# A change to a kernel

A Trainium2 kernel in raw Bass. Each change is traced through the code before it is run; then its result is given, and at the end why.

## The inputs

From the reference program:

~~~python
D_MODEL = 2048
BATCH = 1
SEQ = 512
DEPTH = 1
HEAD_DIM = 64
N_HEADS_A = 16
N_HEADS_B = 16
N_KV_B = 2
REP_B = N_HEADS_B // N_KV_B
D_A = N_HEADS_A * HEAD_DIM
D_B = N_HEADS_B * HEAD_DIM
D_KV_B = N_KV_B * HEAD_DIM
D_MIX = D_A + D_B
IN_COLS = 3 * D_A + D_B + 2 * D_KV_B
N_ALIBI = N_HEADS_A + N_HEADS_B
DILATED_CFG = ((128, 1), (512, 4), (2048, 16))
SWA_WINDOW = 128
BLK = 128
D_FF = -(-(8 * D_MODEL) // (3 * 256)) * 256
EPS = 1e-6
kernel_name = "hybrid_dilated_swa_sink_alibi"
_drawn_inputs = setup_inputs
def setup_inputs(seed: int = 0) -> dict:
    key = jax.random.key(seed)
    ks = jax.random.split(key, 12)
    f32 = jnp.float32
    x = jax.random.normal(ks[0], (BATCH, SEQ, D_MODEL), f32)
    attn_norm = 1.0 + 0.05 * jax.random.normal(ks[1], (DEPTH, D_MODEL), f32)
    w_in = jax.random.normal(ks[2], (DEPTH, D_MODEL, IN_COLS), f32) * D_MODEL ** -0.5
    sinks = 0.5 * jax.random.normal(ks[3], (DEPTH, N_HEADS_B), f32)
    out_norm_a = 1.0 + 0.05 * jax.random.normal(ks[4], (DEPTH, D_A), f32)
    out_norm_b = 1.0 + 0.05 * jax.random.normal(ks[5], (DEPTH, D_B), f32)
    w_out = jax.random.normal(ks[6], (DEPTH, D_MIX, D_MODEL), f32) * D_MIX ** -0.5
    ffn_norm = 1.0 + 0.05 * jax.random.normal(ks[7], (DEPTH, D_MODEL), f32)
    w_gate = jax.random.normal(ks[8], (DEPTH, D_MODEL, D_FF), f32) * D_MODEL ** -0.5
    w_up = jax.random.normal(ks[9], (DEPTH, D_MODEL, D_FF), f32) * D_MODEL ** -0.5
    w_down = jax.random.normal(ks[10], (DEPTH, D_FF, D_MODEL), f32) * D_FF ** -0.5
    final_norm = 1.0 + 0.05 * jax.random.normal(ks[11], (D_MODEL,), f32)
    return {"x": x, "attn_norm": attn_norm, "w_in": w_in, "sinks": sinks,
            "out_norm_a": out_norm_a, "out_norm_b": out_norm_b, "w_out": w_out,
            "ffn_norm": ffn_norm, "w_gate": w_gate, "w_up": w_up, "w_down": w_down,
            "final_norm": final_norm}
def setup_inputs(seed=0):
    import zlib
    import numpy as np
    out = dict(_drawn_inputs(seed))
    spreads = {}
    factors = {}
    for name, (base, spread) in spreads.items():
        noise = np.random.default_rng([zlib.crc32(name.encode()), seed]).standard_normal(out[name].shape)
        drawn = base * np.exp(spread * noise) if base else spread * noise
        out[name] = __import__('jax').numpy.asarray(drawn.astype(out[name].dtype))
    for name, factor in factors.items():
        out[name] = (out[name] * factor).astype(out[name].dtype)
    return out
~~~

## The kernel

This version passes the check below. Parts that the changes do not touch are left out, as marked.

~~~python
import numpy as np
import concourse.bass as bass
from concourse import mybir
from concourse.alu_op_type import AluOpType as ALU
ACT = mybir.ActivationFunctionType
AX_X = mybir.AxisListType.X
F32 = mybir.dt.float32
F32R = mybir.dt.float32r
BYTES = 4
P = 128
SEQ = 512
D = 2048
DH = 64
HEADS = 16
D_A = HEADS * DH
D_KV = 2 * DH
IN_COLS = 3 * D_A + D_A + 2 * D_KV
FF = 5632
EPS = 1e-6
NT = SEQ // P
KD = D // P
NC = D // SEQ
PAIRS = HEADS // 2
RING = 4
AHEAD = RING - 1
UNIT = 512
# ... lines 27 to 30 left out
U_PAIR = 8
U_OUT = U_PAIR + 16 * PAIRS
U_DOWN = U_OUT + 64
TILES = FF // P
# ... lines 35 to 47 left out
LOOP_G = 6
BANK_Q, BANK_K, BANK_V = 0, 1, 4
BANK_S = (2, 3)
BANK_PT, BANK_O = 5, 7
# ... lines 52 to 59 stand in the diff
BOTH, CROSS, OTHER, SPREAD = 0, 1, 2, 3
SPREAD_T = 27
S_A = [(3, 2, 0, 0, 512, 768), (2, 3, 0, 0, 384, 384), (0, 3, 384, 0, 128, 0), (1, 2, 0, 0, 256, 128)]
S_B = [(0, 2, 0, 0, 128, 0), (1, 2, 128, 0, 256, 128), (2, 3, 0, 128, 256, 384), (3, 3, 256, 256, 256, 640)]
E_A = {b: (e, k0) for b, _, _, k0, _, e in S_A}
E_B = {b: (e, k0) for b, _, _, k0, _, e in S_B}
PT_A = [[(0, (0, 1, 2, 3), 0)], [(1, (1, 2, 3), 0), (3, (3,), 384)], [(2, (2, 3), 0)]]
# ... lines 67 to 74 stand in the diff
        size = int(np.prod(shape[1:])) * BYTES
        t = nc.alloc_sbuf_tensor_at(name, shape, dt, offset=place)
        if at is None:
            spot[0] = place + (size + 31) // 32 * 32
        assert place + size <= nc.sbuf_usable_end, name
        ends[name] = place + size
        return t
    ends = {}
    ident = sb("ident", [P, P])
    ones = sb("ones", [P, P])
    gains = sb("gains", [P, 2 * KD + 2 * PAIRS])
# ... lines 86 to 90 left out
    sums = sb("sums", [P, NT, NC])
    total = sb("total", [P, NT])
    mean = sb("mean", [P, 8])
    inv = sb("inv", [P, 8])
# ... lines 95 to 98 left out
    raw = sb("raw", [P, RING, UNIT])
    w_hi = sb("w_hi", [P, RING, UNIT], F32R)
    w_lo = sb("w_lo", [P, RING, UNIT], F32R)
    place_x = spot[0]
    h_hi = sb("h_hi", [P, KD, SEQ], F32R)
    place_y = spot[0]
    h_lo = sb("h_lo", [P, KD, SEQ], F32R)
    place_o = spot[0]
    o_t = sb("o_t", [P, 2 * PAIRS, SEQ])
    place_g = spot[0]
    act_hi = sb("act_hi", [P, 4, SEQ], F32R)
# ... lines 110 to 116 stand in the diff
    k_both = {"A": [sb(f"kA_both{h}", [P, SEQ], F32R) for h in range(2)], "B": [sb("kB_both", [P, SEQ], F32R)] * 2}
# ... lines 118 to 123 stand in the diff
    bias = sb("bias", [P, SEQ])
    probs = [sb(f"probs{i}", [P, 10 * P]) for i in range(2)]
    pt_hi = sb("pt_hi", [P, 2, SEQ], F32R)
    pt_lo = sb("pt_lo", [P, 2, SEQ], F32R)
    squares = sb("squares", [P, SEQ])
# ... lines 129 to 134 stand in the diff
    T_SIZE, RAW_SIZE, S_SIZE = 14336, 9216, 7168
    place_t1 = place_x + 8192
    place_raw1, place_raw0 = place_t1 + T_SIZE, place_t1 + T_SIZE + RAW_SIZE
    place_s = place_raw0 + RAW_SIZE
# ... lines 139 to 166 left out
    g_fin = sb("g_fin", [P, D], at=place_att)
    o_fin = sb("o_fin", [P, NC, SEQ], at=place_att + 8192)
    last_hi = sb("last_hi", [P, 12, SEQ], F32R, at=place_att + 16384)
    last_lo = sb("last_lo", [P, 12, SEQ], F32R, at=place_att + 40960)
    bank = [nc.alloc_psum_tensor(f"bank{i}", [P, 512], F32) for i in range(8)]
    def sem(name):
# ... lines 173 to 185 stand in the diff
    kb_hi_done, kb_lo_done = sem("kb_hi_done"), sem("kb_lo_done")
    vt_ready, va_hi_done, va_lo_done = sem("vt_ready"), sem("va_hi_done"), sem("va_lo_done")
    vbt_ready, vb_all_done = sem("vbt_ready"), sem("vb_all_done")
    vb_hi_done, vb_lo_done, zero_done = sem("vb_hi_done"), sem("vb_lo_done"), sem("zero_done")
    k_rest_zero = sem("k_rest_zero")
    s_ready, bias_done, low_done, sunk = sem("s_ready"), sem("bias_done"), sem("low_done"), sem("sunk")
    exp_done, sink_done, den_done, inv_den_done = sem("exp_done"), sem("sink_done"), sem("den_done"), sem("inv_den_done")
    p_ready, pt_ready, pt_hi_done, pt_lo_done = sem("p_ready"), sem("pt_ready"), sem("pt_hi_done"), sem("pt_lo_done")
    pv_done, o_low_done, o_sq_done, o_taken, sq_added = sem("pv_done"), sem("o_low_done"), sem("o_sq_done"), sem("o_taken"), sem("sq_added")
    ssq_ready, act_hi_done, act_lo_done = sem("ssq_ready"), sem("act_hi_done"), sem("act_lo_done")
    grp_ready, grp_taken, y_done = sem("grp_ready"), sem("grp_taken"), sem("y_done")
    gs_done, silu_done, act_done = sem("gs_done"), sem("silu_done"), sem("act_done")
    x_spilled = [sem(f"x_spilled{n}") for n in range(NC)]
    x_back = [sem(f"x_back{n}") for n in range(NC)]
    s_raw_done, s_sum_done, s_hi_done, s_lo_done = sem("s_raw_done"), sem("s_sum_done"), sem("s_hi_done"), sem("s_lo_done")
    t_loaded = [sem(f"t_loaded{r}") for r in range(RING_T)]
    t_sum_done, t_hi_done, t_lo_done, t_used = sem("t_sum_done"), sem("t_hi_done"), sem("t_lo_done"), sem("t_used")
    crossed_done, post_done = sem("crossed_done"), sem("post_done")
    gu_stored = [sem(f"gu_stored{r}") for r in range(2)]
    gu_loaded = [sem(f"gu_loaded{k}") for k in range(CHUNK)]
    neg_gain_done, sign_done = sem("neg_gain_done"), sem("sign_done")
# ... lines 207 to 225 stand in the diff
        if n == 0:
            return w_hi[:, k, :], w_lo[:, k, :]
        return last_hi[:, 4 * n + k - 4, :], last_lo[:, 4 * n + k - 4, :]
    def mix_act(k):
# ... lines 230 to 243 left out
    def double_loads(r, g, d):
        for dst, w in ((t_raw[r][:, 0:2, :, :], w_gate2), (t_raw[r][:, 7:9, :, :], w_up2)):
            yield (dst.rearrange("p j q c -> p (j q) c"),
                   w[512 * d:512 * (d + 1), bass.ds(g * P, P)].rearrange("(k p) c -> p k c", p=P))
    @block.sync
    def _(sp):
# ... lines 250 to 273 stand in the diff
                    load(U_OUT // 4 + 4 * g + n, k, w_out2[bass.ds(g * 512 + P * k, P), 512 * n:512 * (n + 1)])
        for n in range(NC):
            for k in range(8):
                load((U_OUT + 32 + 8 * n + k) // 4, k % 4, w_out2[D_A + P * k:D_A + P * (k + 1), 512 * n:512 * (n + 1)])
        def load_double(i, j):
# ... lines 279 to 281 left out
            sp.wait_ge(t_lo_done, 24 * i + j - 2)
            for dst, src in loads:
                sp.dma_start(dst, src).then_inc(t_loaded[r], 16)
        def store_gu(i, gj):
            dst = gu_mid[bass.ds(LOOP_G * i + gj, 1), :, :].rearrange("o p c -> p (o c)")
# ... lines 287 to 289 left out
        for dst, src in double_loads(2, 0, 2):
# ... lines 291 to 298 left out
        def load_gu(i, k):
            src = gu_mid[bass.ds(8 * i + k, 1), :, :].rearrange("o p c -> p (o c)")
# ... lines 301 to 347 left out
        for t in range(NT - 1):
            sp.wait_ge(scaled, t + 1)
            sp.dma_start(out2[P * t:P * (t + 1), :], x_res[:, t, :]).then_inc(stored, 16)
        sp.wait_ge(scaled, NT)
        sp.dma_start(out2[P * (NT - 1):SEQ, 0:D // 2], x_res[:, NT - 1, 0:D // 2]).then_inc(stored, 16)
        sp.wait_ge(stored, 16 * (NT + 1))
    @block.tensor
    def _(pe):
        def three(out_ap, st_hi, st_lo, mv_hi, mv_lo, start, stop):
# ... lines 357 to 369 stand in the diff
                b = mix_bank(n, q)
                for t in range(NT):
                    mm = nc.tensor.transpose(b[:, P * t:P * (t + 1)], x_mix[n][:, t, P * q:P * (q + 1)], ident[:, :])
                mm.then_inc(xt_ready, 1)
        def spread_r(wide, count, b):
            pe.wait_ge(wide_done, count)
            for t in range(NT):
                mm = nc.tensor.matmul(bank[b][:, P * t:P * (t + 1)], wide[:, t, :], ident[:, :], start=True, stop=True)
            mm.then_inc(rbc_ready, 1)
        def tall_unit(u4, j, b, hh, hl):
            pe.wait_ge(w_lo_done, 4 * u4 + j + 1)
            for k in range(4):
# ... lines 382 to 387 stand in the diff
            nc.tensor.matmul(b[:, :], ah[:, ts], w_hi[:, slot, :], start=first, stop=False, skip_group_check=True)
            nc.tensor.matmul(b[:, :], ah[:, ts], w_lo[:, slot, :], start=False, stop=False, skip_group_check=True)
            return nc.tensor.matmul(b[:, :], al[:, ts], w_hi[:, slot, :], start=False, stop=last, skip_group_check=True)
        def out_unit(g, s):
            n, k = s // 4, s % 4
            pe.wait_ge(w_lo_done, U_OUT + 16 * g + s + 1)
            if n == 0:
                pe.wait_ge(act_lo_done, 4 * g + k + 1)
            for t in range(NT):
# ... lines 397 to 400 left out
                mm = wide_products(t, bank[BANK_G[t]], act_hi[:, k, :], act_lo[:, k, :], k, k, k == 0, k == 3)
# ... lines 402 to 404 left out
        def mix_unit(n, k):
# ... lines 406 to 409 left out
            for t in range(NT):
# ... lines 411 to 414 left out
                mm = wide_products(t, mix_bank(n, t), ah, al, k, k % 4, k == 0, k == 7)
# ... lines 416 to 486 left out
        def attend(s, a, kv):
# ... lines 488 to 547 left out
                weigh_v(a, 2, 1)
                turn_p(a, 3, 1)
            if s == 15:
                weigh_v(a, 3, 0)
# ... lines 552 to 560 stand in the diff
                for j in range(4):
# ... lines 562 to 599 stand in the diff
        with pe.Fori(5, PAIRS) as p:
            pair(p, p - 1, 1)
        for g in range(2):
            for s in range(16):
# ... lines 604 to 606 left out
                if g == 1 and s == 2:
                    pe.wait_ge(sq_added, 2 * PAIRS)
                    pe.wait_ge(pt_lo_done, ROUNDS * PAIRS)
                    for i, kind in enumerate("AB"):
                        for t in range(NT):
                            mm = nc.tensor.matmul(bank[BANK_PT][:, 4 * i + t:4 * i + t + 1],
# ... lines 613 to 639 left out
        for m, (t, n) in enumerate(LAST):
# ... lines 641 to 643 left out
            for k in range(4):
# ... lines 645 to 648 left out
                for mi, ti in todo:
# ... lines 650 to 655 left out
                    mm = three(b[:, :], down_hi[:, k, ts], down_lo[:, k, ts], wh, wl, k == 0, k == 3)
                    if k == 3:
                        mm.then_inc(last_ready, 1)
    @block.scalar
    def _(act):
        def split(u4, s, wait_slot=True):
            act.wait_ge(raw_loaded[s], 16 * (u4 + 1))
            if wait_slot:
# ... lines 664 to 671 stand in the diff
                if before + 4 * n + t > 0:
                    act.wait_ge(sq_done, before + 4 * n + t)
                nc.scalar.activation(out_ap, src[:, t, :], ACT.Square,
                                     accum_out=sums[:, t, n:n + 1]).then_inc(sq_done, 1)
        def q_high(kind, src, count, done):
            act.wait_ge(acc_taken, count)
            for h in range(2):
                own = slice(DH * h, DH * (h + 1))
                nc.scalar.activation(q_both[kind][h][own, :], src[own, :], ACT.Copy).then_inc(done, 1)
        def k_high(count, swap):
            act.wait_ge(acc_taken, count)
            for h in range(2):
                own, to = slice(DH * h, DH * (h + 1)), 1 - h if swap else h
                nc.scalar.activation(k_both["A"][h][DH * to:DH * (to + 1), :], proj[1][own, :],
                                     ACT.Copy).then_inc(ka_hi_done, 1)
        def exps(a, h, blocks, i0):
            kind = HEAD[h][0]
            if i0 == 0 and not (isinstance(a, int) and a == 0 and h < 2):
                act.wait_ge(pt_ready, ROUNDS * a + (-2, 0, 3, 6)[h])
            for i, (b, bk, c0, _, keys, e) in enumerate(blocks):
# ... lines 692 to 695 left out
                col = slice(4 * h + b, 4 * h + b + 1)
# ... lines 697 to 738 left out
        def attend(s, a):
            if s == 0 and not (isinstance(a, int) and a == 0):
                o_lower(a - 1, 3)
            if s == 1 and not (isinstance(a, int) and a == 0):
                o_square(a - 1, 1)
            if s == 1:
                exps(a, 0, S_A[:3], 0)
            if s == 2:
                exps(a, 0, S_A[3:], 3)
            if s == 3:
                act.wait_ge(vt_ready, a + 1)
                nc.scalar.activation(v_both["A"][:, :, 0:4:3, :], bank[BANK_O][:, :].rearrange("p (t h d) -> p t h d", h=2, d=DH),
                                     ACT.Copy).then_inc(va_hi_done, 1)
            if s == 4:
                exps(a, 1, S_A[:3], 0)
            if s == 5:
                pt_high(a, 0, 0)
                exps(a, 1, S_A[3:], 3)
            if s == 6:
                pt_high(a, 0, 1)
            if s == 7:
                pt_high(a, 0, 2)
                exps(a, 2, S_B, 0)
            if s == 8:
                o_lower(a, 0)
            if s in (9, 10, 11):
                pt_high(a, 1, s - 9)
            if s == 11:
                exps(a, 3, S_B, 0)
            if s == 12:
                o_lower(a, 1)
                pt_high(a, 2, 0)
            if s == 13:
                o_square(a, 0)
                pt_high(a, 2, 1)
            if s == 15:
                o_lower(a, 2)
            if s in (14, 15):
                pt_high(a, 3, s - 14)
# ... lines 778 to 816 stand in the diff
        kv_high(1)
        with act.Fori(5, PAIRS) as p:
            pair(p, p - 1)
        def act_high(g, k):
# ... lines 821 to 823 left out
            dst = act_hi if g < 3 else act2_hi
            nc.scalar.activation(dst[:, k, :], o_t[:, 4 * g + k, :], ACT.Copy,
                                 scale=gains[:, G_OUT + 4 * g + k:G_OUT + 4 * g + k + 1]).then_inc(act_hi_done, 1)
        def s_high(j):
            act.wait_ge(s_sum_done, 3 * (j + 1))
            nc.scalar.activation(s_hi[j][:, :, :].rearrange("p a c -> p (a c)"),
                                 s_raws[j == 5][:, 2:9, :].rearrange("p a c -> p (a c)"), ACT.Copy).then_inc(s_hi_done, 1)
# ... lines 831 to 837 stand in the diff
            elif j > 0:
                act.wait_ge(s_lo_done, j)
            g0, g1 = (gains[:, G_FFN + i:G_FFN + i + 1] for i in (k, k + 2))
            top, low = mix_bank(n, q), mix_bank(n, q + 2)
            for slot, b, half, g in ((8, top, 0, g0), (7, top, 1, g0), (1, low, 0, g1), (0, low, 1, g1),
                                     (2, low, 1, neg_gain[:, k + 2:k + 3])):
                nc.scalar.activation(s_raws[j == 5][:, slot, :], b[:, HALF * half:HALF * (half + 1)], ACT.Copy, scale=g).then_inc(s_raw_done, 1)
        def spill_mix(n):
            act.wait_ge(grp_taken, 4 * (G_MIX + n) + 4)
            act.dma_start(x_mid[:, 512 * n:512 * (n + 1)].rearrange("(t p) c -> p t c", p=P), x_mix[n][:, :, :]).then_inc(x_spilled[n], 16)
# ... lines 848 to 884 left out
        for n in range(NC):
            for k in range(8):
# ... lines 887 to 902 left out
                    s_gained(2 * n - 1)
                if n == 3 and k == 3:
                    for i in range(3):
# ... lines 906 to 912 stand in the diff
                if k == 5:
                    s_high(2 * n - 1)
        t_high(0, 0)
        t_high(0, 1)
        spill_mix(NC - 1)
        act.wait_ge(w_used, U_DOWN)
# ... lines 919 to 928 left out
        def six_groups(i):
            for j in range(8, 32):
                first = isinstance(i, int) and i == 0
# ... lines 932 to 987 left out
        def squares_of(m0, count):
            for m in range(m0, m0 + count):
# ... lines 990 to 992 left out
                nc.scalar.activation(junk[:, :], x_res[:, t, 512 * n:512 * (n + 1)], ACT.Square,
                                     accum_out=sums[:, t, n:n + 1]).then_inc(sq_done, 1)
# ... lines 995 to 1003 left out
        act.wait_ge(inv_done, 7)
        act.wait_ge(gained, NC)
        nc.scalar.activation(x_res[:, NT - 1, D // 2:D], o_fin[:, 2:4, :].rearrange("p a c -> p (a c)"), ACT.Copy,
                             scale=inv[:, NT - 1:NT]).then_inc(scaled_act, 1)
        act.wait_ge(scaled_act, 1)
        act.dma_start(out2[P * (NT - 1):SEQ, D // 2:D], x_res[:, NT - 1, D // 2:D]).then_inc(stored, 16)
    @block.vector
    def _(dve):
        def split(u4, s):
            dve.wait_ge(w_hi_done, 4 * u4 + s + 1)
# ... lines 1014 to 1020 stand in the diff
            nc.vector.tensor_tensor(dst, src, hi.bitcast(F32), ALU.subtract).then_inc(done, 1)
        def q_low(kind, src, q, count, done):
            dve.wait_ge(q, count)
            for h in range(2):
                own, other = slice(DH * h, DH * (h + 1)), slice(DH * (1 - h), DH * (2 - h))
                b = q_both[kind][h]
# ... lines 1027 to 1033 stand in the diff
            for t in range(NT):
                ins = nc.vector.tensor_scalar(wide[:, t, :], ones[:, :], scale[:, t:t + 1], None, ALU.mult)
            ins.then_inc(wide_done, 1)
        def take(dst, b, factor, used):
            dve.wait_ge(w_used, used)
            nc.vector.scalar_tensor_tensor(dst, bank[b][:, :], factor, r_bc[:, :], ALU.mult, ALU.mult).then_inc(acc_taken, 1)
        def set_bias(a, h):
            kind, odd, _ = HEAD[h]
            col = slope[:, bass.ds((0 if kind == "A" else HEADS) + 2 * a + odd, 1)]
# ... lines 1043 to 1046 left out
        def lows(a, h, blocks, i0):
            kind = HEAD[h][0]
# ... lines 1049 to 1080 left out
        def kv_low(kv):
            own, other = slice(DH * kv, DH * (kv + 1)), slice(DH * (1 - kv), DH * (2 - kv))
            low_half(k_lo["B"][kv][own, :], kb_all[own, :], k_both["B"][0][own, :], kb_hi_done, 2 * kv + 2, kb_lo_done)
            dve.wait_ge(kb_lo_done, 2 * kv + 1)
            nc.vector.tensor_copy(k_lo["B"][1 - kv][other, :], k_lo["B"][kv][own, :].bitcast(F32)).then_inc(kb_lo_done, 1)
            for h in range(2):
                low_half(v_both["B"][:, :, 1 + h, :], vb_all[:, :, own], v_both["B"][:, :, 3 * h, :], vb_hi_done, 2 * kv + h + 1, vb_lo_done)
        def attend(s, a):
            if s == 0:
                if not (isinstance(a, int) and a == 0):
                    take_o(a - 1, 3)
                set_bias(a, 0)
            if s == 1:
                lows(a, 0, S_A[:3], 0)
            if s == 2:
                lows(a, 0, S_A[3:], 3)
            if s == 3:
                denominators(a, 0)
                low_half(v_both["A"][:, :, 1:3, :], bank[BANK_O][:, :].rearrange("p (t h d) -> p t h d", h=2, d=DH),
                         v_both["A"][:, :, 0:4:3, :], va_hi_done, a + 1, va_lo_done)
                set_bias(a, 1)
            if s == 4:
                lows(a, 1, S_A[:3], 0)
            if s == 5:
                pt_low(a, 0, 0)
                lows(a, 1, S_A[3:], 3)
            if s == 6:
                denominators(a, 1)
                pt_low(a, 0, 1)
                set_bias(a, 2)
            if s == 7:
                pt_low(a, 0, 2)
                lows(a, 2, S_B, 0)
            if s == 8:
                take_o(a, 0)
                denominators(a, 2)
            if s in (9, 10, 11):
                pt_low(a, 1, s - 9)
            if s == 9:
                set_bias(a, 3)
            if s == 10:
                lows(a, 3, S_B, 0)
            if s == 12:
                denominators(a, 3)
                take_o(a, 1)
                pt_low(a, 2, 0)
            if s == 13:
                pt_low(a, 2, 1)
            if s == 15:
# ... lines 1130 to 1206 stand in the diff
        kv_low(1)
        with dve.Fori(5, PAIRS) as p:
            pair(p, p - 1)
        def act_low(g, k):
            dst, hi = (act_lo, act_hi) if g < 3 else (act2_lo, act2_hi)
            dve.wait_ge(act_hi_done, 4 * g + k + 1)
            nc.vector.scalar_tensor_tensor(dst[:, k, :], o_t[:, 4 * g + k, :],
                                           gains[:, G_OUT + 4 * g + k:G_OUT + 4 * g + k + 1],
                                           hi[:, k, :].bitcast(F32), ALU.mult, ALU.subtract).then_inc(act_lo_done, 1)
# ... lines 1216 to 1492 left out
        def attend(a):
            if not (isinstance(a, int) and a == 0):
                add_squares(a - 1, 1)
            scale_rows(a, 0)
            scale_rows(a, 1)
            scale_rows(a, 2)
            scale_rows(a, 3)
            add_squares(a, 0)
        nc.gpsimd.memset(ones[:, :], 1.0).then_inc(ones_done, 1)
        nc.gpsimd.memset(half[:, :], -0.5).then_inc(ones_done, 1)
        for kind in "AB":
# ... lines 1504 to 1516 left out
def constants():
# ... lines 1518 to 1520 left out
    dist = np.where(times > 0, d, BIG).astype(np.float32)
    lnm = np.log(np.maximum(times, 1).astype(np.float64)).astype(np.float32)
    e = i + P - np.arange(2 * P)[None, :]
    band = np.where((e >= 0) & (e < WINDOW), e, BIG).astype(np.float32)
    idx = np.arange(2 * HEADS, dtype=np.float64)
    s = np.exp2(-8.0 * (idx + 1.0) / (2 * HEADS)).astype(np.float32)
# ... lines 1527 to 1540 stand in the diff
        args[name] = nc.dram_tensor(f"in_{name}", a.shape, mybir.dt.from_np(a.dtype), kind="ExternalInput").ap()
    args["x_mid"] = nc.dram_tensor("x_mid", (SEQ, D), F32, kind="Internal").ap()
    args["gu_mid"] = nc.dram_tensor("gu_mid", (TILES, P, 2 * SEQ), F32, kind="Internal").ap()
    args["out"] = nc.dram_tensor("out_x", (1, SEQ, D), F32, kind="ExternalOutput").ap()
    build(nc, **args)
    r = run_bass_kernel_spmd(nc, [arrays], core_ids=[0])
    return r.results[0]["out_x"]
~~~

## The check

Each version is built for the chip and then run in the instruction-level simulator with its race detector on. The run must end, and the outputs must be finite and agree with the reference within bounds. A version can fail by a data race, a semaphore race, a deadlock, NaN or inf, wrong values, a read of memory that it has not written, or a refusal by the build. The simulator fills memory that was never written with NaN and refuses most reads of bytes that still belong to an earlier tile.

## Change 1, to the kernel above

~~~diff
--- before.py
+++ after.py
@@ -52,8 +52,15 @@
 BANK_G = (0, 4, 6, 1)
 BANK_X = (2, 3, 5, 7)
 BANK_SET = (BANK_G, BANK_X)
-START_SPLITS = ([(0, 0), (0, 1)], [(0, 2)], [(0, 3), (1, 0)], [(1, 1)])
-FIRST_SQ = 4 * (NC - 1)
+X_PARTS = ((0, 1), (1, 2), (2, 4), (4, 6), (6, 8), (8, 12), (12, 16))
+X_ORDER = ("x0", "w0", "x1", "x2", "w1", "x3", "w2", "x4", "w3", "x5", "w4", "x6", "w5", "w6", "w7")
+HEAD_START = (("h", 0), ("w", 0), ("h", 1), ("h", 2), ("h", 3), ("w", 1), ("h", 4), ("h", 5), ("w", 2), ("h", 6), ("h", 7),
+              ("w", 3), ("h", 8), ("h", 9), ("w", 4), ("h", 10), ("h", 11), ("w", 5), ("h", 12), ("h", 13), ("w", 6), ("h", 14),
+              ("h", 15), ("w", 7), ("w", 8), ("w", 9), ("w", 10))
+CB_KB, CB_VB = 32, 33
+BANK_KB, BANK_VB = 2, 3
+WARM = 12
+FIRST_SQ = NT
 LAST = [(t, n) for n in range(NC) for t in (0, 1)] + [(t, n) for t in (2, 3) for n in range(NC)]
 LAST_BANK = (0, 4, 6, 1, 2, 3, 5, 7)
 PRODUCTS = [(1, 6, 0, 0), (4, 0, 0, 1), (0, 4, 1, 0), (6, 3, 1, 1), (2, 5, 2, 0), (3, 1, 2, 1), (5, 2, 3, 0)]
@@ -67,8 +74,7 @@
 PT_B = [[(0, (0, 1), 0), (1, (1, 2), 256)], [(2, (2, 3), 0), (3, (3,), 256)]]
 ROUNDS = 10
 HEAD = [("A", 0, 0), ("A", 1, 3), ("B", 0, 6), ("B", 1, 8)]
-def build(nc, x, attn_norm, w_in, sinks, out_norm_a, out_norm_b, w_out, ffn_norm,
-          w_gate, w_up, w_down, final_norm, c_dist, c_lnm, c_band, c_slope, c_ident, x_mid, gu_mid, out):
+def build(nc, x, x_turned, gain_cols, w_in, sinks, w_out, w_gate, w_up, w_down, final_norm, c_dist, c_lnm, c_band, c_slope, c_ident, x_mid, gu_mid, out):
     spot = [(nc.sbuf_base + 63) // 64 * 64]
     def sb(name, shape, dt=F32, at=None):
         place = spot[0] if at is None else at
@@ -110,7 +116,7 @@
     act_lo = sb("act_lo", [P, 4, SEQ], F32R)
     kb_all = sb("kb_all", [P, SEQ], at=place_g)
     vb_all = sb("vb_all", [P, NT, P], at=place_g + 2048)
-    x_first = sb("x_first", [P, NT, D], at=place_o)
+    x_first = sb("x_first", [P, KD, SEQ], at=place_o)
     place_att = spot[0]
     proj = [sb(f"proj{i}", [P, SEQ]) for i in range(2)]
     q_both = {g: [sb(f"q{g}_both{h}", [P, SEQ], F32R) for h in range(2)] for g in "AB"}
@@ -118,6 +124,7 @@
     k_lo = {g: [sb(f"k{g}_lo{h}", [P, SEQ], F32R) for h in range(2)] for g in "AB"}
     v_both = {g: sb(f"v{g}_both", [P, NT, 4, DH], F32R) for g in "AB"}
     o_low = sb("o_low", [P, SEQ])
+    places_row = (place_g + 4096, ends["proj1"], ends["kB_lo1"])
     dist = sb("dist", [P, SEQ])
     lnm = sb("lnm", [P, SEQ])
     band = sb("band", [P, 2 * P], at=place_w)
@@ -129,6 +136,7 @@
     sq_sum = {"A": sb("sq_a", [P, SEQ]), "B": sb("sq_b", [P, SEQ])}
     r_bc = sb("r_bc", [P, SEQ])
     low = sb("low", [P, 16])
+    x_row = [sb(f"x_row{t}", [P, D], at=at) for t, at in enumerate((*places_row, ends["probs1"]))]
     den = sb("den", [P, 16])
     inv_den = sb("inv_den", [P, 16])
     sink_exp = sb("sink_exp", [P, 8])
@@ -173,13 +181,14 @@
         return nc.alloc_semaphore(name)
     raw_loaded = [sem(f"raw_loaded{i}") for i in range(RING)]
     w_hi_done, w_lo_done, w_used = sem("w_hi_done"), sem("w_lo_done"), sem("w_used")
-    x_loaded = [sem(f"x_loaded{i}") for i in range(2 * NC)]
+    x_loaded = [sem(f"x_loaded{i}") for i in range(len(X_PARTS))]
+    row_loaded = [sem(f"row_loaded{t}") for t in range(NT)]
     x_again = [sem(f"x_again{i}") for i in range(NC)]
     consts_loaded, ident_loaded, ones_done, gains_loaded = sem("consts_loaded"), sem("ident_loaded"), sem("ones_done"), sem("gains_loaded")
     xt_ready, xt_hi_done, xt_lo_done = sem("xt_ready"), sem("xt_hi_done"), sem("xt_lo_done")
-    sq_done, sq_last_done, total_done, mean_done, inv_done = sem("sq_done"), sem("sq_last_done"), sem("total_done"), sem("mean_done"), sem("inv_done")
+    sq_done, total_done, mean_done, inv_done = sem("sq_done"), sem("total_done"), sem("mean_done"), sem("inv_done")
     wide_done, rbc_ready, rbc_done = sem("wide_done"), sem("rbc_ready"), sem("rbc_done")
-    acc_taken, gains_turned, gains_done = sem("acc_taken"), sem("gains_turned"), sem("gains_done")
+    acc_taken = sem("acc_taken")
     qa_hi_done, qa_lo_done = sem("qa_hi_done"), sem("qa_lo_done")
     ka_hi_done, ka_lo_done = sem("ka_hi_done"), sem("ka_lo_done")
     qb_hi_done, qb_lo_done = sem("qb_hi_done"), sem("qb_lo_done")
@@ -207,19 +216,18 @@
     neg_done, gfin_loaded = sem("neg_done"), sem("gfin_loaded")
     scaled, stored = sem("scaled"), sem("stored")
     last_ready, gained, scaled_act = sem("last_ready"), sem("gained"), sem("scaled_act")
-    w_in2, w_out2 = w_in[0], w_out[0]
+    w_out2 = w_out[0]
     w_gate2, w_up2, w_down2 = w_gate[0], w_up[0], w_down[0]
     x2, out2 = x[0], out[0]
-    gain_rows = probs[0]
     G_ATTN, G_FFN, G_OUT = 0, KD, 2 * KD
     block = nc.Block()
     block.__enter__()
     def col_in(kind, p):
-        return {"q": 0, "k": D_A, "v": 2 * D_A, "qb": 3 * D_A}[kind] + p * P
+        return {"q": 0, "k": PAIRS, "v": 2 * PAIRS, "qb": 3 * PAIRS}[kind] + p
     def ahead(v4, s):
         return (v4, AHEAD) if s == 0 else (v4 + 1, s - 1)
-    def x_bank(k):
-        return bank[BANK_X[k % 4]]
+    def x_part(k):
+        return next(i for i, (k0, k1) in enumerate(X_PARTS) if k0 <= k < k1)
     def mix_bank(n, q):
         return bank[BANK_SET[n % 2][q]]
     def last_weights(n, k):
@@ -250,24 +258,21 @@
         def load(u4, s, src, first=False):
             if not first:
                 sp.wait_ge(w_lo_done, 4 * u4 - 3 + s)
-            dst = raw[:, s, :]
-            if len(src.shape) == 3:
-                dst = dst.rearrange("p (k c) -> p k c", c=P)
-            sp.dma_start(dst, src).then_inc(raw_loaded[s], 16)
-        def tall(w, j, col):
-            return w[512 * j:512 * (j + 1), bass.ds(col, P)].rearrange("(k p) c -> p k c", p=P)
-        sp.dma_start(ident[:, :], c_ident).then_inc(ident_loaded, 16)
-        for n in range(2 * NC):
-            cols = slice(256 * n, 256 * (n + 1))
-            sp.dma_start(x_first[:, :, cols], x2[:, cols].rearrange("(t p) c -> p t c", p=P)).then_inc(x_loaded[n], 16)
-            if n % 2:
-                load(0, n // 2, tall(w_in2, n // 2, 4 * D_A), first=True)
-        for j in range(4):
-            load(1, j, tall(w_in2, j, 4 * D_A + D_KV))
+            sp.dma_start(raw[:, s, :], src).then_inc(raw_loaded[s], 16)
+        def tall(cb, j):
+            return w_in[bass.ds(cb, 1), j, :, :].rearrange("o p c -> (o p) c")
+        for what in X_ORDER:
+            m = int(what[1:])
+            if what[0] == "x":
+                k0, k1 = X_PARTS[m]
+                sp.dma_start(x_first[:, k0:k1, :],
+                             x_turned[P * k0:P * k1, :].rearrange("(k p) c -> p k c", p=P)).then_inc(x_loaded[m], 16)
+            else:
+                load(m // 4, m % 4, tall((CB_KB, CB_VB)[m % 2], m // 2), first=m < 4)
         with sp.Fori(0, PAIRS) as p:
             for c, kind in enumerate(("q", "k", "v", "qb")):
                 for j in range(4):
-                    load(U_PAIR // 4 + 4 * p + c, j, tall(w_in2, j, col_in(kind, p)))
+                    load(U_PAIR // 4 + 4 * p + c, j, tall(col_in(kind, p), j))
         with sp.Fori(0, 2) as g:
             for n in range(NC):
                 for k in range(4):
@@ -357,13 +362,6 @@
             nc.tensor.matmul(out_ap, st_hi, mv_hi, start=start, stop=False, skip_group_check=True)
             nc.tensor.matmul(out_ap, st_hi, mv_lo, start=False, stop=False, skip_group_check=True)
             return nc.tensor.matmul(out_ap, st_lo, mv_hi, start=False, stop=stop, skip_group_check=True)
-        def turn_x(k):
-            if k >= 4:
-                pe.wait_ge(xt_lo_done, k - 3)
-            b = x_bank(k)
-            for t in range(NT):
-                mm = nc.tensor.transpose(b[:, P * t:P * (t + 1)], x_first[:, t, P * k:P * (k + 1)], ident[:, :])
-            mm.then_inc(xt_ready, 1)
         def turn_mix(n):
             pe.wait_ge(grp_taken, 4 * (G_MIX + n) + 4)
             for q in range(NT):
@@ -382,6 +380,16 @@
                 ws = slice(P * k, P * (k + 1))
                 mm = three(bank[b][:, :], w_hi[:, j, ws], w_lo[:, j, ws], hh[:, 4 * j + k, :], hl[:, 4 * j + k, :],
                            j == 0 and k == 0, j == 3 and k == 3)
+            mm.then_inc(w_used, 1)
+        def first_unit(m):
+            j = m // 2
+            pe.wait_ge(w_lo_done, m + 1)
+            for k in range(4):
+                ws = slice(P * k, P * (k + 1))
+                if m % 2 == 0:
+                    pe.wait_ge(xt_lo_done, 4 * j + k + 1)
+                mm = three(bank[(BANK_KB, BANK_VB)[m % 2]][:, :], w_hi[:, m % 4, ws], w_lo[:, m % 4, ws],
+                           h_hi[:, 4 * j + k, :], h_lo[:, 4 * j + k, :], j == 0 and k == 0, j == 3 and k == 3)
             mm.then_inc(w_used, 1)
         def wide_products(t, b, ah, al, k, slot, first, last):
             ts = slice(P * t, P * (t + 1))
@@ -552,9 +560,9 @@
                 weigh_v(a, 3, 1)
         def pair(p, a, kv):
             for c, b in enumerate((BANK_Q, BANK_K, BANK_V, BANK_K)):
-                if c == 0:
-                    pe.wait_ge(acc_taken, 1 if a is None else 4 * p - 1)
-                if c in (1, 3):
+                if c == 0 and a is not None:
+                    pe.wait_ge(acc_taken, 4 * p - 1)
+                if c == 3 or c == 1 and a is not None:
                     pe.wait_ge(acc_taken, 4 * p + c + 1)
                 if c == 2 and a is not None:
                     pe.wait_ge(acc_taken, 4 * p + 1)
@@ -562,38 +570,18 @@
                     tall_unit(U_PAIR // 4 + 4 * p + c, j, b, h_hi, h_lo)
                     if a is not None:
                         attend(4 * c + j, a, kv)
-                    if a is None and c == 0 and j == 1:
+                    if a is None and c == 1 and j == 2:
+                        pe.wait_ge(ident_loaded, 16)
+                        spread_r(squares[:, :].rearrange("p (t c) -> p t c", c=P), 1, BANK_PT)
+                    if a is None and c == 2 and j == 0:
                         pe.wait_ge(acc_taken, 2)
                         turn_v().then_inc(vbt_ready, 1)
-                    if a is None and c == 3 and j == 2:
-                        pe.wait_ge(gains_loaded, 16 * 4)
-                        n = KD + 2 * PAIRS
-                        nc.tensor.transpose(bank[BANK_PT][:, 0:n], gain_rows[0:n, P:2 * P], ident[0:n, 0:n]).then_inc(gains_turned, 1)
-        pe.wait_ge(ident_loaded, 16)
-        for k in range(8):
-            if k % 2 == 0:
-                pe.wait_ge(x_loaded[k // 2], 16)
-            turn_x(k)
-            if k == 1:
-                pe.wait_ge(gains_loaded, 16)
-                nc.tensor.transpose(bank[BANK_Q][:, 0:KD], gain_rows[0:KD, 0:P],
-                                    ident[0:KD, 0:KD]).then_inc(gains_turned, 1)
-        pe.wait_ge(gains_done, 1)
-        for s in range(8):
-            if s < 4:
-                pe.wait_ge(xt_lo_done, 4 * s + 4)
-            tall_unit(s // 4, s % 4, (BANK_Q, BANK_K)[s // 4], h_hi, h_lo)
-            if s < 2:
-                for k in range(8 + 4 * s, 12 + 4 * s):
-                    if k % 2 == 0:
-                        pe.wait_ge(x_loaded[k // 2], 16)
-                    turn_x(k)
-            if s == 6:
-                pe.wait_ge(xt_lo_done, KD)
-                spread_r(squares[:, :].rearrange("p (t c) -> p t c", c=P), 1, BANK_PT)
-        pe.wait_ge(rbc_done, 1)
+        pe.wait_ge(ones_done, 1)
+        for _ in range(WARM):
+            nc.tensor.matmul(bank[BANK_O][:, 0:P], ones[:, :], ones[:, :], start=True, stop=True)
+        for m in range(8):
+            first_unit(m)
         pair(0, None, 0)
-        pe.wait_ge(gains_done, 2)
         pair(1, 0, 0)
         with pe.Fori(2, 5) as p:
             pair(p, p - 1, 0)
@@ -664,8 +652,8 @@
                 act.wait_ge(w_used, 4 * u4 + s - 3)
             nc.scalar.activation(w_hi[:, s, :], raw[:, s, :], ACT.Copy).then_inc(w_hi_done, 1)
         def x_high(k):
-            act.wait_ge(xt_ready, k + 1)
-            nc.scalar.activation(h_hi[:, k, :], x_bank(k)[:, :], ACT.Copy,
+            act.wait_ge(x_loaded[x_part(k)], 16)
+            nc.scalar.activation(h_hi[:, k, :], x_first[:, k, :], ACT.Copy,
                                  scale=gains[:, G_ATTN + k:G_ATTN + k + 1]).then_inc(xt_hi_done, 1)
         def x_square(src, n, out_ap, before):
             for t in range(NT):
@@ -778,39 +766,41 @@
         def pair(p, a):
             for s in range(16):
                 split(*ahead(U_PAIR // 4 + 4 * p + s // 4, s % 4))
-                if a is not None:
-                    attend(s, a)
-                if s == 1 and a is not None:
+                attend(s, a)
+                if s == 1:
                     q_high("B", proj[1], 4 * p + 2, qb_hi_done)
                 if s == 5:
-                    if a is not None:
-                        act.wait_ge(s_ready, 16 * a + 8)
+                    act.wait_ge(s_ready, 16 * a + 8)
                     q_high("A", proj[0], 4 * p + 3, qa_hi_done)
                 if s in (9, 10):
                     k_high(4 * p + 4, s == 10)
-                if s == 2 and a is None:
+        def pair_0():
+            for s in range(16):
+                split(*ahead(U_PAIR // 4 + s // 4, s % 4))
+                if s < NT:
+                    act.wait_ge(row_loaded[s], 16)
+                    nc.scalar.activation(x_row[s][:, :], x_row[s][:, :], ACT.Square, accum_out=sums[:, s, 0:1]).then_inc(sq_done, 1)
+                if s == 10:
                     kv_high(0)
-        act.dma_start(gain_rows[0:KD, 0:P], attn_norm[0, :].rearrange("(k p) -> k p", p=P)).then_inc(gains_loaded, 16)
-        act.wait_ge(gains_done, 1)
-        for n in range(NC):
-            for k in range(4 * n, 4 * n + 4):
-                x_high(k)
-            for u4, slot in START_SPLITS[n]:
-                split(u4, slot, wait_slot=u4 > 0)
-            act.wait_ge(x_loaded[2 * n], 16)
-            act.wait_ge(x_loaded[2 * n + 1], 16)
-            for m in ((), (0,), (), (1,))[n]:
-                x_square(x_first[:, :, SEQ * m:SEQ * (m + 1)], m, probs[1][:, 0:512], 0)
+                if s == 11:
+                    q_high("A", proj[0], 3, qa_hi_done)
+                if s in (13, 14):
+                    k_high(4, s == 14)
+        act.dma_start(gains[:, :], gain_cols).then_inc(gains_loaded, 16)
+        act.dma_start(ident[:, :], c_ident).then_inc(ident_loaded, 16)
+        act.wait_ge(gains_loaded, 16)
+        for what, m in HEAD_START:
+            if what == "w":
+                split(m // 4, m % 4, wait_slot=m >= 4)
+            else:
+                x_high(m)
+            if (what, m) == ("h", 11):
+                for t in range(NT):
+                    act.dma_start(x_row[t][:, :], x2[P * t:P * (t + 1), :]).then_inc(row_loaded[t], 16)
         for dst, src in ((dist, c_dist), (lnm, c_lnm), (band, c_band), (slope, c_slope), (sink, sinks[0, :].partition_broadcast(P))):
             act.dma_start(dst[:, :], src).then_inc(consts_loaded, 16)
-        for src, r0, n in ((ffn_norm, 0, KD), (out_norm_a, KD, PAIRS), (out_norm_b, KD + PAIRS, PAIRS)):
-            act.dma_start(gain_rows[r0:r0 + n, P:2 * P], src[0, :].rearrange("(k p) -> k p", p=P)).then_inc(gains_loaded, 16)
-        for s in range(3, 8):
-            split(*ahead(s // 4, s % 4))
-            if s == 3:
-                x_square(x_first[:, :, 2 * SEQ:3 * SEQ], 2, probs[1][:, 0:512], 0)
+        pair_0()
         act.wait_ge(consts_loaded, 16 * 5)
-        pair(0, None)
         pair(1, 0)
         with act.Fori(2, 5) as p:
             pair(p, p - 1)
@@ -831,7 +821,7 @@
         def s_gained(j):
             n, q = j // 2, j % 2
             k = 4 * n + q
-            act.wait_ge(xt_ready, KD + k + 3)
+            act.wait_ge(xt_ready, k + 3)
             if j == 5:
                 act.wait_ge(x_spilled[0], 16)
                 act.wait_ge(x_spilled[1], 16)
@@ -906,7 +896,7 @@
                         act.wait_ge(x_spilled[i], 16)
                     act.wait_ge(y_done, 16)
                     act.wait_ge(sq_done, FIRST_SQ + 12)
-                    act.wait_ge(xt_ready, KD + 12)
+                    act.wait_ge(xt_ready, 12)
                     for r in range(2):
                         for dst, src in double_loads(r, 0, r):
                             act.dma_start(dst, src).then_inc(t_loaded[r], 16)
@@ -1014,7 +1004,7 @@
             nc.vector.tensor_tensor(w_lo[:, s, :], raw[:, s, :], w_hi[:, s, :].bitcast(F32), ALU.subtract).then_inc(w_lo_done, 1)
         def x_low(k):
             dve.wait_ge(xt_hi_done, k + 1)
-            nc.vector.scalar_tensor_tensor(h_lo[:, k, :], x_bank(k)[:, :], gains[:, G_ATTN + k:G_ATTN + k + 1],
+            nc.vector.scalar_tensor_tensor(h_lo[:, k, :], x_first[:, k, :], gains[:, G_ATTN + k:G_ATTN + k + 1],
                                            h_hi[:, k, :].bitcast(F32), ALU.mult, ALU.subtract).then_inc(xt_lo_done, 1)
         def low_half(dst, src, hi, q, count, done):
             dve.wait_ge(q, count)
@@ -1027,7 +1017,7 @@
                 nc.vector.tensor_tensor(b[other, :], src[own, :], b[own, :].bitcast(F32), ALU.subtract).then_inc(done, 1)
         def row_means(count):
             dve.wait_ge(sq_done, FIRST_SQ + 16 * (count - 1))
-            nc.vector.tensor_reduce(total[:, :], sums[:, :, :], AX_X, ALU.add).then_inc(total_done, 1)
+            nc.vector.tensor_reduce(total[:, :], sums[:, :, 0:1 if count == 1 else NC], AX_X, ALU.add).then_inc(total_done, 1)
             dve.wait_ge(total_done, count)
             nc.vector.tensor_scalar(mean[:, 0:NT], total[:, :], 1.0 / D, EPS, ALU.mult, ALU.add).then_inc(mean_done, 1)
         def widen_r(wide, scale):
@@ -1130,77 +1120,75 @@
                 take_o(a, 2)
             if s in (14, 15):
                 pt_low(a, 3, s - 14)
+        def k_lower(p):
+            for h in range(2):
+                own = slice(DH * h, DH * (h + 1))
+                low_half(k_lo["A"][h][own, :], proj[1][own, :], k_both["A"][h][own, :], ka_hi_done,
+                         4 * p + h + 1, ka_lo_done)
         def pair(p, a):
             u = U_PAIR + 16 * p
             for s in range(16):
                 split(*ahead(U_PAIR // 4 + 4 * p + s // 4, s % 4))
-                if s == 0 and a is not None:
+                if s == 0:
                     dve.wait_ge(ka_hi_done, 4 * p)
                     dve.wait_ge(ka_lo_done, 2 * p)
                     take(proj[1][:, :], BANK_K, -0.125, u)
-                if s == 0 and a is None:
-                    take(proj[0][:, :], BANK_K, 1.0, u)
                 if s == 8:
                     take(proj[1][:, :], BANK_K, 1.0, u + 8)
-                if a is not None:
-                    attend(s, a)
-                if s == 1 and a is not None:
+                attend(s, a)
+                if s == 1:
                     q_low("B", proj[1], qb_hi_done, 2 * p, qb_lo_done)
-                if s == 2 and a is None:
-                    kv_low(0)
                 if s == 4:
-                    if a is None:
-                        dve.wait_ge(vbt_ready, 1)
-                    else:
-                        dve.wait_ge(vt_ready, p)
+                    dve.wait_ge(vt_ready, p)
                     take(proj[0][:, :], BANK_Q, -0.125, u + 4)
                 if s == 6:
                     q_low("A", proj[0], qa_hi_done, 2 * (p + 1), qa_lo_done)
                 if s == 9:
-                    for h in range(2):
-                        own = slice(DH * h, DH * (h + 1))
-                        low_half(k_lo["A"][h][own, :], proj[1][own, :], k_both["A"][h][own, :], ka_hi_done,
-                                 4 * p + h + 1, ka_lo_done)
+                    k_lower(p)
                 if s == 12:
                     take(proj[0][:, :], BANK_V, 1.0, u + 12)
-                if s == 15 and a is None:
-                    dve.wait_ge(gains_turned, 2)
-                    nc.vector.tensor_copy(gains[:, KD:2 * KD + 2 * PAIRS], bank[BANK_PT][:, 0:KD + 2 * PAIRS]).then_inc(gains_done, 1)
-                    dve.wait_ge(gains_done, 2)
+        def pair_0():
+            for s in range(16):
+                split(*ahead(U_PAIR // 4 + s // 4, s % 4))
+                if s == 4:
+                    row_means(1)
+                if s == 5:
+                    dve.wait_ge(ones_done, 2)
+                    dve.wait_ge(inv_done, 1)
+                    widen_r(squares[:, :].rearrange("p (t c) -> p t c", c=P), inv)
+                if s == 7:
+                    dve.wait_ge(rbc_ready, 1)
+                    nc.vector.tensor_copy(r_bc[:, :], bank[BANK_PT][:, :]).then_inc(rbc_done, 1)
+                    dve.wait_ge(rbc_done, 1)
+                    take(kb_all[:, :], BANK_KB, 1.0, 7)
+                    take(proj[0][:, :], BANK_VB, 1.0, 8)
+                if s == 10:
+                    dve.wait_ge(vbt_ready, 1)
+                    take(proj[0][:, :], BANK_Q, -0.125, U_PAIR + 4)
+                if s == 11:
+                    take(proj[1][:, :], BANK_K, 1.0, U_PAIR + 8)
+                if s == 12:
+                    kv_low(0)
+                    q_low("A", proj[0], qa_hi_done, 2, qa_lo_done)
+                if s == 13:
+                    take(proj[0][:, :], BANK_V, 1.0, U_PAIR + 12)
+                if s == 15:
+                    k_lower(0)
                     nc.vector.tensor_scalar(neg_gain[:, :], gains[:, G_FFN:G_FFN + KD], -1.0, None, ALU.mult).then_inc(neg_gain_done, 1)
         for kind in "AB":
             for h in range(2):
                 rest = slice(DH * (1 - h), DH * (2 - h))
                 nc.vector.memset(k_lo[kind][h][rest, :].bitcast(F32), 0.0).then_inc(k_rest_zero, 1)
-        dve.wait_ge(gains_turned, 1)
-        nc.vector.tensor_copy(gains[:, 0:KD], bank[BANK_Q][:, 0:KD]).then_inc(gains_done, 1)
-        dve.wait_ge(gains_done, 1)
-        for n in range(NC):
-            for k in range(4 * n, 4 * n + 4):
-                x_low(k)
-            for u4, slot in START_SPLITS[n]:
-                split(u4, slot)
-        for t in range(NT):
-            row = x_first[:, t, SEQ * (NC - 1):D]
-            nc.vector.tensor_tensor_reduce(probs[1][:, SEQ:2 * SEQ], row, row, 1.0, 0.0, ALU.mult, ALU.add,
-                                           sums[:, t, NC - 1:NC]).then_inc(sq_last_done, 1)
-            dve.wait_ge(sq_last_done, t + 1)
-        split(1, 2)
-        dve.wait_ge(ones_done, 2)
-        row_means(1)
-        dve.wait_ge(inv_done, 1)
-        widen_r(squares[:, :].rearrange("p (t c) -> p t c", c=P), inv)
-        for s in range(4, 8):
-            split(*ahead(1, s % 4))
-            if s == 7:
-                dve.wait_ge(rbc_ready, 1)
-                nc.vector.tensor_copy(r_bc[:, :], bank[BANK_PT][:, :]).then_inc(rbc_done, 1)
-                dve.wait_ge(rbc_done, 1)
-                take(kb_all[:, :], BANK_Q, 1.0, 4)
+        dve.wait_ge(gains_loaded, 16)
+        for what, m in HEAD_START:
+            if what == "w":
+                split(m // 4, m % 4)
+            else:
+                x_low(m)
+        pair_0()
         dve.wait_ge(consts_loaded, 16 * 5)
         nc.vector.tensor_scalar(neg_sink[:, :], sink[:, :], -1.0, None, ALU.mult).then_inc(neg_done, 1)
         dve.wait_ge(neg_done, 1)
-        pair(0, None)
         pair(1, 0)
         with dve.Fori(2, 5) as p:
             pair(p, p - 1)
@@ -1527,14 +1515,20 @@
     slope = np.tile(np.concatenate([s[0::2], s[1::2]])[None, :], (P, 1)).astype(np.float32)
     return {"c_dist": dist, "c_lnm": lnm, "c_band": band, "c_slope": np.ascontiguousarray(slope),
             "c_ident": np.eye(P, dtype=np.float32)}
-INPUTS = ["x", "attn_norm", "w_in", "sinks", "out_norm_a", "out_norm_b", "w_out", "ffn_norm",
-          "w_gate", "w_up", "w_down", "final_norm"]
+INPUTS = ["x", "sinks", "w_out", "w_gate", "w_up", "w_down", "final_norm"]
+def laid_out(inputs):
+    x, w_in = np.asarray(inputs["x"]), np.asarray(inputs["w_in"])
+    cols = [np.asarray(inputs[name])[0].reshape(-1, P).T for name in ("attn_norm", "ffn_norm", "out_norm_a", "out_norm_b")]
+    w_in = w_in[0].reshape(4, 4, P, IN_COLS // P, P).transpose(3, 0, 2, 1, 4).reshape(IN_COLS // P, 4, P, 4 * P)
+    return {"x_turned": np.ascontiguousarray(x[0].T), "gain_cols": np.ascontiguousarray(np.concatenate(cols, axis=1)),
+            "w_in": np.ascontiguousarray(w_in)}
 def kernel(**inputs):
     import concourse.bacc as bacc
     from concourse.bass_utils import run_bass_kernel_spmd
     nc = bacc.Bacc("TRN2", target_bir_lowering=False, num_devices=1)
     arrays, args = {}, {}
     given = {name: np.ascontiguousarray(inputs[name]) for name in INPUTS}
+    given.update(laid_out(inputs))
     given.update(constants())
     for name, a in given.items():
         arrays[f"in_{name}"] = a
~~~

### Trace

**Step 1. Hunks in order.**
- Constants: `X_PARTS`, `X_ORDER`, `HEAD_START`, `BANK_KB, BANK_VB = 2, 3`, `WARM`, and `FIRST_SQ` from 12 to 4.
- Signature: norm arguments go; `x_turned` and `gain_cols` arrive.
- SBUF: `x_first` becomes [P, 16, 512]; four `x_row` tiles alias other tiles.
- Semaphores: 7 `x_loaded`, 4 `row_loaded`; `sq_last_done`, `gains_turned`, `gains_done` go.
- SP: `tall` indexes blocks; x and w loads interleave.
- PE: `turn_x` goes; `first_unit` and warm matmuls arrive; waits in `pair` change.
- ACT: `x_high` reads SBUF; `pair_0` squares rows; `xt_ready` thresholds lose KD.
- DVE: `x_low`, `row_means`, `k_lower`, `pair_0`, and the start.
- Host: `laid_out`.

**Step 2. Host layout.** IN_COLS is 4352, so there are 34 column blocks. The reshape (4,4,128,34,128), transposed (3,0,2,1,4), gives (cb, j, p, k, c); row 512j+128k+p of w_in lands at [cb, j, p, 128k+c]. `tall` yields [128, 512], the shape of `raw[:, s, :]`. Blocks q 0, k 8, v 16, qb 24, KB 32, VB 33 equal the old columns over 128. `gain_cols` is 16+16+8+8 = 48 wide in the order of G_ATTN, G_FFN, G_OUT, and `gains` is 48 wide. `x_turned` is (2048, 512); chunk k is its rows 128k on. Every name in the new signature is supplied.

**Step 3. Do the `x_row` aliases overlap live data?** Each row is 8192 bytes.
- Row 0 is place_g+4096 to +12288, inside `act_hi`/`act_lo` (16384 bytes) and past `kb_all` and `vb_all`, which end at +4096.
- Row 1 starts at `ends["proj1"]`: the four `q_both` tiles, 4×2048.
- Row 2 starts at `ends["kB_lo1"]`: both `v_both` tiles, 2×4096. The early `k_lo` memsets end just below it.
- Row 3 starts at `ends["probs1"]`: `pt_hi` and `pt_lo`, 2×4096.

`x_first` is 32768 bytes, exactly `o_t`, as before. No total grows.

**Step 4. Could the new owners overwrite a row early?** ACT squares rows 0 to 3 at s=0..3 and increments `sq_done`. DVE `row_means(1)` waits `sq_done` 4, and every `take` comes later on DVE. `q_high` waits `acc_taken` 3, so row 1 is finished. `kv_high(0)` runs at s=10; its body is left out, but ACT is a strict FIFO and row 2 was squared at s=2. DVE writes `v_both` in `kv_low` after `row_means`. The `pt` tiles are first written in pair 1. Before the row DMAs no printed line touches these bytes; some Pool start lines are left out.

**Step 5. Loads and the slot ring at the head.** SP issues x0, w0, x1, x2, w1, x3, w2, x4, w3, x5, then w4 waits `w_lo_done` 1. That needs h0 and w0, both issued. w5 needs 2: h1..h3 come from x1 and x2. w6 needs 3 (h4, h5 from x3), w7 needs 4 (h6, h7 from x4). No load waits on a later one.

ACT `split` for w4 waits `w_used` 1: `first_unit(0)` needs `xt_lo_done` 4, passed long before. w6 waits 3: unit 2 needs h0..h7 and w2. w8 waits 5: unit 4 needs h8..h11. w10 waits 7: unit 6 needs h15 and w6, both earlier in `HEAD_START`. DVE walks the same list. The list ends at m=10, and `pair_0` opens with `ahead(2, 0)` = (2, 3), which is m=11. There is no gap or repeat.

**Step 6. `first_unit` products.** Even m goes to bank 2, odd m to bank 3, j = m//2, slot m%4. Start is at j=0, k=0, stop at j=3, k=3. Odd units skip the `xt_lo_done` wait, but the preceding even unit waited for the same four chunks. The groups sit in different banks, so by the Trainium skill's PSUM page neither start clears the other's written bits.

**Step 7. Does `pair_0` deadlock?** PE unit 14 (c=1, j=2) is followed by `spread_r`, which waits `wide_done`.
- DVE s=4 needs four squares. ACT s=3 needs `w_used` 11, unit 10, already split.
- DVE s=5 splits m=16, needing `w_used` 13; unit 12 precedes the block. It then widens.
- DVE s=7 splits m=18, needing `w_used` 15, which is unit 14, issued before `spread_r`. Then `rbc_ready`, and `acc_taken` becomes 1 and 2.
- PE unit 16 needs `w_lo_done` 17, from s=5; `turn_v` then waits `acc_taken` 2.
- DVE s=10 splits m=21 with `w_used` 18 and waits `vbt_ready`; takes Q, count 3. s=11 takes K, count 4.
- PE c=3 waits 4; units 16 to 19 need only splits up to m=19, from s=8.
- ACT s=11 waits 3, s=13 waits 4. DVE s=12 waits for `kv_high` and `q_high`, from ACT s=10 and 11; ACT there needs at most `w_used` 19. s=13 needs 21, met by unit 20.

Nothing circles.

**Step 8. Takes and projections.** The order KB, VB, Q, K, V gives counts 1 to 5, so pair 1 continues at 6, as `4*p+2` expects. Takes wait `w_used` 7, 8, 12, 16, 20, each the last unit of its bank. `proj[0]` as VB is replaced at s=10 after `vbt_ready`, and Q is replaced at s=13 after `q_low` saw `qa_hi_done` 2. `proj[1]` is replaced in pair 1 after `ka_hi_done` 4 and `ka_lo_done` 2; `pair_0` gives 4 and 2.

**Step 9. Removed PE waits and banks.** c=0 and c=1 of pair 0 use banks 0 and 1, which no engine reads earlier now. Banks 2 and 3 are rewritten in pair 1, after PE has waited `acc_taken` 4, past both KB and VB takes. Bank 5 is copied before `acc_taken` 1. Warm matmuls write bank 7 after `ones_done` 1; the first increment belongs to `ones`, the second to `half`, in order on one engine. Nobody reads that warm output.

**Step 10. Sums.** `sums[:, :, 0:1]` is [P,4,1], reduced to `total` [P,4]; columns 1 to 3 are unwritten and unread. Each row gives the full 2048-term sum. The squares no longer wait on each other, but their outputs and accumulator cells are disjoint. `row_means(2)` waits 4+16, agreeing with `FIRST_SQ`.

**Step 11. Constants and counts.** `gains` is waited for on ACT and DVE; `ident` on PE before `spread_r`. `neg_sink` and `consts_loaded` precede pair 1. `xt_ready` loses exactly the 16 increments of `turn_x`; both printed thresholds drop KD. `xt_lo_done` still totals 16. Left-out lines could name removed objects; none printed does.

**Step 12. Weighing.** No printed fault stands. The riskiest access is the row DMA over `q_both`, `v_both` and `pt`; `dve.wait_ge(sq_done, FIRST_SQ + 16 * (count - 1))` ahead of every take closes it. Residual risk lies in unseen lines such as `kv_high` and the Pool start. The forecast is a pass.

Verdict before the run: it passes the check (chance of passing: 84 in 100).

### Result

The version failed with a data race.

~~~text
RaceCondition: Single-core race (core 0)
WRITE(proj0_74) without proper synchronization with prior op READ(proj0_74) which is DVE instruction #60, but this WRITE is only synchronized with DVE instructions through #56.
Prior Instruction I-15678 : DVE TensorTensor wait:S[qa_hi_done]>=2 out=[dt.float32r@qA_both0_76_set+32768:[[512, 64], [1, 512]]] in=[dt.float32@proj0_74_set:[[512, 64], [1, 512]], dt.float32@qA_both0_76_set:[[512, 64], [1, 512]]] op=AluOpType.subtract  update:S[qa_lo_done]++1
Current Instruction I-15683 : DVE TensorScalarPtr wait:S[w_used]>=20 out=[dt.float32@proj0_74_set:[[512, 128], [1, 512]]] in=[dt.float32@bank4_set:[[512, 128], [1, 512]], 1, dt.float32@r_bc_101_set:[[512, 128], [1, 512]]] op0=AluOpType.mult reverse0=False op1=AluOpType.mult reverse1=False apply_transpose=False is_tensor_scalar_addr=False is_scalar_tensor_tensor=True is_tensor_tensor_scan=False negate_second_output=False  update:S[acc_taken]++1
~~~

## Trying a fix

The message sets the write of `proj[0]` by `take(proj[0][:, :], BANK_V, ...)` at s=13 of DVE `pair_0` against the first subtract of `q_low` at s=12, DVE instruction #60, which reads `proj[0]` and increments `qa_lo_done`. Step 8 counted only `qa_hi_done` 2, which proves that ACT has read the tile. The other wait, `w_used` 20, comes from unit 19, which needs `w_lo_done` 20, issued at s=8, before `q_low`. The coverage through #56 fits `kv_low`'s wait for `kb_lo_done` 1. The old `pair` had `q_low` at s=6 and this take at s=12, so `w_used` then covered the reads. The change put them side by side in `pair_0`. A repair can make the take wait for both subtracts, `qa_lo_done` 2. The other printed takes into `proj` keep a covering wait.

~~~diff
--- before.py
+++ after.py
@@ -1172,4 +1172,5 @@
                     q_low("A", proj[0], qa_hi_done, 2, qa_lo_done)
                 if s == 13:
+                    dve.wait_ge(qa_lo_done, 2)
                     take(proj[0][:, :], BANK_V, 1.0, U_PAIR + 12)
                 if s == 15:
~~~

`q_low` increments `qa_lo_done` once per half, so 2 is reached exactly when both reads of `proj[0]` are complete. Both increments are issued by DVE before the new wait, and need only `qa_hi_done` from ACT at s=11, so no deadlock arises and no count changes. The remaining risk is a second fault hidden behind this one, in pair 1, in the reused `x_row` bytes, or in left-out lines tuned to the old order. A pass is likely. Chance of passing: 79 in 100.

The patched version passed the check.

The pass confirms the missing ordering on `proj[0]`, and no second fault showed in the simulator; the patched version was not run on a chip. `dve.wait_ge(qa_lo_done, 2)` cures the fault with a real completion wait on both halves and leaves the change whole. It gives up only the freedom to start the take before those two subtracts finish. No other printed place shows the same gap.

## Why change 1 failed

The rule, for two VectorE instructions such as the message's: an overwrite needs a semaphore path from the earlier read, or an explicit drain between them, even on one engine. Before the change the split of s=8, which `w_used` vouches for, followed that read.

On a chip, likely only the checker objects. The Trainium skill's PSUM page calls VectorE's queue strict FIFO, and its VectorE page's measured hazard is read-after-write, removed by one intervening op; this write-after-read was not run.

The trace in hindsight. Step 8 went wrong: "Q is replaced at s=13 after `q_low` saw `qa_hi_done` 2". That semaphore says nothing about `q_low`'s own reads of `proj[0]`; DVE program order was taken as completion. The same step did name `ka_lo_done` 2 for `proj[1]`, so the missing `qa_lo_done` stood beside it.

Step 4 closed `v_both` over row 2 with "ACT is a strict FIFO", also too little for this checker. A path does exist: ACT's s=10 split waits `w_used` 18, which needs DVE's s=6 split, after `row_means(1)` waited `sq_done` 4.

Step 12 ranked the row DMAs riskiest and missed the moved `q_low`.

To carry over. When a change moves a read closer to a later overwrite on the same engine, trace the semaphore waits which that engine passes up to and including the overwrite's back to the newest instruction of that engine they prove complete, and check that the read is not newer.
